# A change to a kernel

A Trainium2 kernel in raw Bass. Each change is traced through the code before it is run; then its result is given, and at the end why.

## The inputs

From the reference program:

~~~python
D_MODEL = 1024
BATCH = 1
SEQ = 256
DEPTH = 1
HEAD_DIM = 64
ROPE_DIM = HEAD_DIM // 4
ROPE_THETA = 500000.0
Q_BLOCK = 128
EPS = 1e-6
NEG_INF = -1e30
FORCED_SCORE = 1e6
NSA_HEADS = 8
NSA_KV_HEADS = 2
NSA_GROUP = NSA_HEADS // NSA_KV_HEADS
CMP_LEN = 32
CMP_STRIDE = 16
CMP_HIDDEN = 128
SLC_BLOCK = 64
SLC_TOPN = 8
WINDOW = 512
DSA_HEADS = 8
KV_LORA = 128
NOPE_DIM = HEAD_DIM - ROPE_DIM
IDX_HEADS = 8
IDX_DIM = 64
IDX_TOPK_MAX = 256
D_FF = ((8 * D_MODEL + 3 * 256 - 1) // (3 * 256)) * 256
IN_SPLITS = (NSA_HEADS * HEAD_DIM,) + (NSA_KV_HEADS * HEAD_DIM,) * 6 + (
    3 * NSA_HEADS, DSA_HEADS * HEAD_DIM, KV_LORA, ROPE_DIM, IDX_HEADS * IDX_DIM, IDX_DIM, IDX_HEADS)
IN_WIDTH = sum(IN_SPLITS)
GRID_W = 64
CTX_LEN = 256
CHUNK = 64
GLA_HEADS = 4
GLA_DK = 64
GLA_DV = 128
GLA_GATE_RANK = 16
GLA_GATE_TAU = 16.0
RET_HEADS = 4
RET_DK = 128
RET_DV = 128
RET_GAMMA_EXP0 = 5
ROPE_BASE = 10000.0
N_EXPERTS = 16
EC_CAPACITY_FACTOR = 2
EXPERT_FF = 1408
N_ADA = 6
def setup_inputs(seed=0):
    out = dict(first_inputs(seed))
    for name, value in second_inputs(seed + 1).items():
        if name != "x":
            out[name + "_2"] = value
    return out
def setup_inputs(seed=0):
    import zlib
    import numpy as np
    out = dict(_drawn_inputs(seed))
    spreads = {}
    factors = {'g_post_mix': 2.863,
     'g_post_ffn': 3.322,
     'cmp_pe': 2.953,
     'cmp_b1': 8.0,
     'cmp_b2': 8.0,
     'g_kv_norm': 3.778,
     'norm1_w_2': 5.189,
     'gla_gate_b_2': 5.672,
     'gla_norm_w_2': 8.0,
     'ret_norm_w_2': 8.0,
     'norm2_w_2': 5.898}
    for name, (base, spread) in spreads.items():
        noise = np.random.default_rng([zlib.crc32(name.encode()), seed]).standard_normal(out[name].shape)
        drawn = base * np.exp(spread * noise) if base else spread * noise
        out[name] = jnp.asarray(drawn.astype(out[name].dtype))
    for name, factor in factors.items():
        out[name] = (out[name] * factor).astype(out[name].dtype)
    return out
~~~

## The kernel

This version passes the check below. Parts that the changes do not touch are left out, as marked.

~~~python
import math
import numpy as np
import concourse.bass as bass
from concourse import mybir
from contextlib import ExitStack
F32 = mybir.dt.float32
U32 = mybir.dt.uint32
R32 = mybir.dt.float32r
ALU = mybir.AluOpType
ACT = mybir.ActivationFunctionType
AX = mybir.AxisListType
# ... lines 12 to 21 stand in the diff
Z_COLS = (1024, 1056)
# ... lines 23 to 27 left out
    for g, (_, w) in enumerate(groups):
# ... lines 29 to 32 left out
DENSE = {"in1": (G_IN1, 8), "out1": (G_OUT, 8), "gu": (G_GU, 8), "dn": (G_OUT, 22), "in2": (G_IN2, 8), "out2": (G_OUT, 8)}
PLAN = {k: dense_plan(*v) for k, v in DENSE.items()}
PLAN_CTX = dense_plan(G_CTX, 8)
def weave(done, counts, needs, main, turns):
    out = []
    while any(done[k] < counts[k] for k in main):
        for k in turns:
            if done[k] < counts[k] and all(done[a] >= n for a, n in needs.get((k, done[k]), ())):
                out.append(k)
                done[k] += 1
    return out
def schedules():
    n = {"p": 3, "f": 40, "0": 18, "1": 18, "i": 24, "d": 7, "c": 14}
    done = dict.fromkeys(n, 0)
    att = weave(done, n, {}, "p", "fp")
    needs = {}
# ... lines 49 to 54 left out
    att += "f" * (n["f"] - done["f"])
    n = {"u": 8, "n": 5}
# ... lines 57 to 67 stand in the diff
def const_table():
# ... lines 69 to 99 left out
    al, bl = a % 64, b % 64
# ... lines 101 to 110 left out
    tt = np.stack([p, p + 128], axis=1)
# ... lines 112 to 117 left out
        at, parts = 0, []
# ... lines 119 to 130 left out
PO = {}
_at = 0
for _n, _w in PCOLS:
    PO[_n] = (_at, _w)
# ... lines 135 to 149 left out
    def sig(self, name, *index):
        engine, lane, *event = name.split()
        key = f"{engine}_{lane}"
        if key not in self.sems:
            self.sems[key] = self.make(f"s_{key}")
        n = self.count[key] = self.count.get(key, 0) + 1
        if event:
            if self.dry:
                assert (name, *index) not in self.value, (name, index)
                self.value[(name, *index)] = n
            assert self.value[(name, *index)] == n, (name, index)
        self.latest[engine] = (self.sems[key], n)
        return self.sems[key], 1
    def at(self, name, *index):
        if self.dry:
            return None, 0
        engine, lane, _ = name.split()
        return self.sems[f"{engine}_{lane}"], self.value[(name, *index)]
# ... lines 168 to 172 left out
    def wait_ge(self, s, v):
        if s is not None and self.met.get(id(s), 0) < v:
            self.met[id(s)] = v
            self.e.wait_ge(s, v)
class Dry:
    def then_inc(self, s, n):
        return self
    def wait_ge(self, s, v):
        pass
# ... lines 182 to 189 left out
def build(nc, D, out, coff):
    ctx = ExitStack()
    with ctx:
# ... lines 193 to 197 left out
        sig, at, prev = book.sig, book.at, book.prev
        ncst = D["consts"].shape[1]
        CT = sb("CT", ncst)
        PT = sb("PT", NPAR)
# ... lines 202 to 207 left out
        ring = sb("ring", NRING)
        arena = sb("arena", ARENA)
        PS = ctx.enter_context(nc.psum_tensor("PS", [128, 8, 512], F32))
        PSF = PS[:, :, :].rearrange("p b n -> p (b n)")
        Xv = X[:, :].rearrange("p (t d) -> p t d", t=2)
        top = [0]
        places = {}
        def al(n):
            o = top[0]
            top[0] += n
            assert top[0] <= ARENA, (top[0], ARENA)
            v = arena[:, o:o + n]
            places[id(v)] = (v, arenaR[:, o:o + n])
            return v
        def rnd(v):
            return places[id(v)][1]
        def two(v):
            return v.rearrange("p (t d) -> p t d", t=2)
        mods2, mc2, affs2, lg = al(2048), al(64), al(48), al(8)
# ... lines 227 to 232 left out
        top[0] = at_start
        pr = al(2 * 2544)
# ... lines 235 to 237 left out
        top[0] = top_pr
        QT, DQT, IQT = al(1024), al(1024), al(1024)
# ... lines 240 to 251 left out
        top[0] = at_start
        Y1, s21, st2 = al(2048), al(8), al(4)
        Y1v = two(Y1)
        top[0] = top_pr
        HH2, gq = al(2048), al(1024)
        SG, SR = arena[:, ARENA - 2048:ARENA - 1024], arena[:, ARENA - 1024:ARENA]
        top[0] = base
        GU, th = al(22 * 256), al(512)
# ... lines 260 to 266 left out
        top[0] = base_c
        Y2, s22, GUH = al(2048), al(8), al(5632)
        Y2v = two(Y2)
        top[0] = bottom2
        hT2 = al(2048)
# ... lines 272 to 274 left out
        junk3, st3 = al(2048), al(4)
        top[0] = base2
        pj = al(2 * 3616)
        pjv = two(pj)
        pjg = al(1024)
        GW2, GBr2 = pjg[:, 0:512], pjg[:, 512:1024]
        OG, OR = pjv[:, :, 512:1024], pjv[:, :, 1568:2080]
# ... lines 282 to 295 stand in the diff
        top[0] = base2
        junkf, st4, YE, AF, s4, AT, m8, MK, RKN = al(2048), al(4), al(4096), al(32), al(8), al(256), al(8), al(32), al(32)
# ... lines 298 to 301 left out
        def C(name, lo=0, hi=None):
            late, o, w = coff[name]
            return (CT2 if late else CT)[:, o + lo:o + (w if hi is None else hi)]
        def PR(name, lo=0, hi=None):
            o, w = PO[name]
# ... lines 307 to 312 stand in the diff
        sinA = C("sinA").rearrange("p (t c) -> p t c", t=2).unsqueeze(2)
        once = {k: sem(f"s_{k}") for k in ("c1", "x", "consts", "par", "ga1m", "ga1f", "ga2m", "ga2f", "b2v", "x2", "gqm", "gqf",
                                           "ctx", "gw", "rlog", "gateb", "consts2", "gw2", "gateb2", "gnorm", "fin", "out")}
        def loaded(name):
            return once[name], 16
# ... lines 318 to 321 left out
        SRC, ORDER = {}, []
# ... lines 323 to 325 left out
        def want_ada(n):
            u = n % 24
            want("ada", n, (D["w_ada"] if n < 24 else D["w_ada_2"])[u], SLOT)
        def want_dense(S, i):
            g, k0, kk = PLAN[S][i]
            n = kk * DENSE[S][0][g][1]
            want(S, i, D["w_" + S][i][:, 0:n], n)
        n_ada = 0
        for n_ada in range(8):
# ... lines 335 to 338 left out
        n_ada = 8
# ... lines 340 to 353 left out
        for k in FFN:
# ... lines 355 to 360 left out
                want("ctx", i, D["w_ctx"][i][:, 0:n], n)
# ... lines 362 to 374 stand in the diff
        for grp in range(4):
# ... lines 376 to 383 left out
                HIGH[S, i] = len(HIGH)
        high_before = {}
        for (S, i), j in HIGH.items():
            high_before[S, i] = next((k for k, v in HIGH.items() if v == j - NHIGH), None)
        PLACE, BEFORE, uses, holder = {}, {}, [0] * (NRAW + NHIGH), [None] * (NRAW + NHIGH)
# ... lines 389 to 395 stand in the diff
            BEFORE[k] = [holder[x] for x in range(s, s + m) if holder[x] is not None]
            for x in range(s, s + m):
                holder[x] = k
        def slot(name, i):
            s, n = PLACE[name, i]
            w = SRC[name, i][1]
            return Slot(ring[:, s * SLOT:s * SLOT + w], ringR[:, s * SLOT:s * SLOT + w], (s_ring[s], 16 * n))
        def high(S, i):
            o = (NRAW + HIGH[S, i] % NHIGH) * SLOT
# ... lines 405 to 410 stand in the diff
                return at("pe cmp mm", i)
# ... lines 412 to 416 left out
        def out_ready(S, g, t):
            last = max(i for i, x in enumerate(PLAN[S]) if x[0] == g)
# ... lines 419 to 424 stand in the diff
            cact, parts = (cact1, ada_parts) if n < 24 else (cact2, ada_parts) if n < 32 else (cact3, ada_parts3)
            return cact.rearrange("p (k m) -> p k m", k=8), parts[:, 256 * (n % 2):256 * (n % 2) + 256]
# ... lines 427 to 433 left out
        def tensor(e):
            w = Waits(e)
            mm = e.matmul
# ... lines 437 to 468 stand in the diff
                    b = banks[k // 2 % len(banks)]
                    w.wait_ge(*at(f"v {S} x0"))
                    w.wait_ge(*at(f"a {S} x1"))
                    for f in free(k):
                        w.wait_ge(*f)
                    for j in (k, k + 1):
                        for t in range(2):
                            i = tr(PS[:, b, 256 * (j % 2) + 128 * t:256 * (j % 2) + 128 * t + 128], two(junk)[:, t, 128 * j:128 * j + 128])
                    i.then_inc(*sig(f"pe {S} tr", k))
                    yield
            def dense(S, xh, xl, bank, free):
                groups, nk = DENSE[S]
                for n, (g, k0, kk) in enumerate(PLAN[S]):
                    wc = groups[g][1]
# ... lines 483 to 730 left out
                def free(g, t):
                    return [at("v nf h", 6), at("a nf h", 4)] if g < 2 else [at("v gu gn", g - 2, t)]
                d = dense("gu", tile(rnd(HH3)), tile(rnd(hT)), lambda g, t: 2 * (g % 2) + t, free)
# ... lines 734 to 740 left out
            def context():
# ... lines 742 to 776 left out
                L, KW = two(CX[:, 0:1024]), CX[:, 1024:2048].rearrange("p (d t n) -> p d t n", d=2, t=2)
# ... lines 778 to 821 left out
            lanes = {"g": ffn(), "c": context()}
            for k in FFN:
# ... lines 824 to 871 stand in the diff
# ... lines 872 to 884 left out
                for d in range(2):
                    for t in range(2):
                        w.wait_ge(*at("v gla ke", 7))
                        w.wait_ge(*at("a gla qs", 7))
                        if d:
                            w.wait_ge(*at("v gla pm", 0, t))
                        for h in range(4):
# ... lines 892 to 899 stand in the diff
                        for d in range(2):
                            w.wait_ge(*at("v gla pm", 1, 1))
                            i = mm(PS[:, 4 + t, 128 * h:128 * h + 128], PM[d][:, 512 * t + 128 * h:512 * t + 128 * h + 128],
                                   pjv[:, t, 512 + 128 * h:640 + 128 * h], start=first, stop=False, skip_group_check=True)
                            first = False
# ... lines 905 to 922 left out
                for k in range(4):
# ... lines 924 to 929 left out
                    if k % 2:
                        i.then_inc(*sig("pe gla ot", k // 2))
# ... lines 932 to 937 stand in the diff
                    for k in range(4):
# ... lines 939 to 946 stand in the diff
                            i.then_inc(*sig("pe ret tr", n, k // 2))
                yield
                for h in range(4):
# ... lines 950 to 958 left out
                    w.wait_ge(*at("v ret pr", h))
# ... lines 960 to 965 stand in the diff
                            mm(PS[:, b, 0:128], p[:, 256 * j + 128 * t:256 * j + 128 * t + 128], pjv[:, j, 2592 + 128 * h:2720 + 128 * h], start=j == 0, stop=j == 1)
                        mm(PS[:, b, 128:384], RQT[:, 256 * h + 128 * t:256 * h + 128 * t + 128], SR[:, 256 * h:256 * h + 256], start=True, stop=True).then_inc(*sig("pe ret o", h, t))
                    yield
                yield
                for k in range(4):
# ... lines 971 to 976 left out
# ... lines 977 to 988 stand in the diff
                pass
# ... lines 990 to 1082 left out
        def vector(e):
            w = Waits(e)
            tt, ts, cp = e.tensor_tensor, e.tensor_scalar, e.tensor_copy
            def stt(o, a, s, b, o0, o1):
                return e.scalar_tensor_tensor(out=o, in0=a, scalar=s, in1=b, op0=o0, op1=o1)
            def chain():
                w.wait_ge(*prev("v"))
            def silu(name, cols, cact, th):
                ov = cact.rearrange("p (k m) -> p k m", k=8)
                m = 32 // len(cols)
                for n, c in enumerate(cols):
                    t8 = th[:, 8 * n:8 * n + 8]
                    w.wait_ge(*at(f"a {name} th", n))
                    stt(t8, t8, 1.0, PR(c), ALU.add, ALU.mult).then_inc(*sig(f"v {name} th", n))
                    chain()
# ... lines 1098 to 1121 stand in the diff
                stt(dst[:, 0:8], mv[:, base_ + 8:base_ + 16, which], 1.0, g, ALU.add, ALU.mult)
                cp(dst[:, 8:16], mv[:, base_:base_ + 8, which]).then_inc(*sig(f"v {S} affine"))
            def norm(S, src, junk, st, banks, aff, dst):
# ... lines 1125 to 1138 left out
            def halves(S, j, hi, lo):
                chain()
                cp(hi, lo[0]).then_inc(*sig(f"v {S} xh", j))
                chain()
                tt(lo[1], lo[0], hi, ALU.subtract).then_inc(*sig(f"v {S} xl", j))
            def pieces(x, o):
                return x[:, o:o + 512], rnd(x)[:, o:o + 512]
            def low(S, n):
                if n < len(PLAN[S]):
                    s = slot(S, n)
                    w.wait_ge(*s.ready)
                    w.wait_ge(*at(f"a {S} hi", n))
                    tt(s.viewr, s.view, high(S, n), ALU.subtract).then_inc(*sig(f"v {S} lo", n))
            def group_end(S, n):
                g, k0, kk = PLAN[S][n]
                return g if k0 + kk == DENSE[S][1] else None
# ... lines 1155 to 1487 left out
            def log_sigmoid(S, dst, x, u):
                chain()
                stt(u, x, -1.0, x, ALU.mult, ALU.max).then_inc(*sig(f"v {S} abs"))
                w.wait_ge(*at(f"a {S} ln"))
                return stt(dst, x, 0.0, u, ALU.min, ALU.subtract)
# ... lines 1493 to 1575 left out
            for t in range(2):
                post("dn", t, Y2v, s22, mods[:, 1024:2048])
# ... lines 1578 to 1584 stand in the diff
            chain()
            for j in range(4):
                cp(rnd(HH4)[:, 512 * j:512 * j + 512], hT2[:, 512 * j:512 * j + 512]).then_inc(*sig("v in2 xh", j))
            w.wait_ge(*at("pe in2 z"))
            chain()
            for j in range(4):
# ... lines 1591 to 1603 stand in the diff
                w.wait_ge(*at("g ret gate", n))
                for t in range(2):
                    for h in range(4):
                        o = O[:, t, 128 * h:128 * h + 128]
# ... lines 1608 to 1633 stand in the diff
                    for t in range(2):
                        w.wait_ge(*at("a gla kn", n))
                        tt(KN[:, d, t, :], EK[n % 2][:, 0:256], pjv[:, t, 256:512], ALU.mult).then_inc(*sig("v gla kn", n))
# ... lines 1637 to 1690 left out
                cp(hT2[:, 0:512], PS[:, 0, :]).then_inc(*sig("v gla ot"))
                yield
            def retention():
# ... lines 1694 to 1704 stand in the diff
                        tt(tv[:, 0], x1, cb, ALU.mult)
# ... lines 1706 to 1739 left out
                for t in range(2):
# ... lines 1741 to 1744 left out
                    ts(sv[:, 0, t, :], sv[:, 0, t, :], 1.0 / 128, None, ALU.mult).then_inc(*sig("v ret"))
                    chain()
                    tt(o4, o4, sv[:, 0, t, :].unsqueeze(2).broadcast_to([128, 4, 128]), ALU.subtract).then_inc(*sig("v ret mean", t))
# ... lines 1748 to 1765 stand in the diff
                w.wait_ge(*out_ready("out2", 1, t))
# ... lines 1767 to 1841 left out
        def scalar(e):
# ... lines 1843 to 1846 left out
            def chain():
                w.wait_ge(*prev("a"))
# ... lines 1849 to 1860 stand in the diff
            def norm(S, src, junk, st, banks, aff, dst, free=()):
# ... lines 1862 to 1868 left out
                for k in range(0, 8, 2):
                    if k % 4 == 0:
# ... lines 1871 to 1874 left out
                        else:
                            for j in (k, k + 1):
                                i = act(dst[:, 256 * j:256 * j + 256], PS[:, b, 256 * (j % 2):256 * (j % 2) + 256], ACT.Identity,
                                        scale=aff[:, j:j + 1], bias=aff[:, 8 + j:9 + j])
                            i.then_inc(*sig(f"a {S} h", k))
                    yield
            def top_half(S, n):
                if n < len(PLAN[S]):
                    s = slot(S, n)
                    w.wait_ge(*s.ready)
                    if high_before[S, n] is not None:
                        w.wait_ge(*used(*high_before[S, n]))
                    act(high(S, n), s.view, ACT.Copy).then_inc(*sig(f"a {S} hi", n))
            def group_end(S, n):
                g, k0, kk = PLAN[S][n]
                return g if k0 + kk == DENSE[S][1] else None
# ... lines 1891 to 2061 left out
            def log_sigmoid(S, u):
                w.wait_ge(*at(f"v {S} abs"))
                act(u, u, ACT.Exp, scale=-1.0).then_inc(*sig(f"a {S} exp"))
                chain()
                act(u, u, ACT.Ln, bias=1.0).then_inc(*sig(f"a {S} ln"))
            def context():
# ... lines 2068 to 2093 left out
                KW = CX[:, 1024:2048].rearrange("p (d t n) -> p d t n", d=2, t=2)
# ... lines 2095 to 2112 left out
            lanes = {"g": ffn(), "c": context()}
# ... lines 2114 to 2127 left out
            w.wait_ge(*at("v ctx pre", 1))
# ... lines 2129 to 2149 stand in the diff
                    w.wait_ge(*ready[t])
                    for h in range(4):
                        chain()
# ... lines 2153 to 2165 stand in the diff
                for d in range(2):
# ... lines 2167 to 2187 left out
                yield
# ... lines 2189 to 2199 stand in the diff
                for h in range(4):
                    act(DM[:, 512 * h:512 * h + 512], C("Rm"), ACT.Exp, scale=lg[:, 4 + h:5 + h])
                    act(TH[:, 512 * h:512 * h + 512], C("Rp"), ACT.Exp, scale=lg[:, h:h + 1]).then_inc(*sig("a ret dm", h))
                yield
                yield
# ... lines 2205 to 2212 stand in the diff
                        w.wait_ge(*at("v ret ga"))
                        act(GAr, GAr, ACT.Exp).then_inc(*sig("a ret ga"))
                    yield
                    yield
                    yield
# ... lines 2218 to 2231 stand in the diff
            for t in range(2):
# ... lines 2233 to 2260 left out
        def gpsimd(e):
            w = Waits(e)
            def chain():
                w.wait_ge(*prev("g"))
# ... lines 2265 to 2289 left out
            for h in range(4):
                dm, t_ = DM[:, 512 * h:512 * h + 512], TH[:, 512 * h:512 * h + 512]
                w.wait_ge(*at("a ret dm", h))
                e.tensor_tensor(dm, dm, t_, ALU.mult).then_inc(*sig("g ret"))
# ... lines 2294 to 2299 stand in the diff
                    th_, gg = TH[:, 512 * (2 * n + t):512 * (2 * n + t) + 512], pjv[:, t, c0:c0 + 512]
                    w.wait_ge(*at("a ret th", n, t))
                    e.tensor_scalar(th_, th_, 0.5, 0.5, ALU.mult, ALU.add).then_inc(*sig("g ret"))
                    chain()
                    e.tensor_tensor(gg, gg, th_, ALU.mult).then_inc(*sig("g ret"))
# ... lines 2305 to 2314 stand in the diff
            w.wait_ge(*at("a nr sq", 1))
# ... lines 2316 to 2319 left out
        def sync(e):
            w = Waits(e)
            for k in ORDER:
                s, _ = PLACE[k]
# ... lines 2324 to 2354 left out
        c0, n = groups[g]
# ... lines 2356 to 2374 left out
    gate, up = I["w_gate_up"][0][:, 0:2816], I["w_gate_up"][0][:, 2816:]
    gu = [x[:, f:f + 256] for f in range(0, 2816, 256) for x in (gate, up)]
# ... lines 2377 to 2436 left out
~~~

## The check

Each version is built for the chip and then run in the instruction-level simulator with its race detector on. The run must end, and the outputs must be finite and agree with the reference within bounds. A version can fail by a data race, a semaphore race, a deadlock, NaN or inf, wrong values, a read of memory that it has not written, or a refusal by the build. The simulator fills memory that was never written with NaN and refuses most reads of bytes that still belong to an earlier tile.

## Change 1, to the kernel above

~~~diff
--- before.py
+++ after.py
@@ -12,10 +12,11 @@
 SLOT = 2048
 NRAW = 9
 NHIGH = 3
+KEPT = 4
 EPS = 1e-6
 NEG = -1e30
 G_IN1 = [(0, 512), (512, 512), (1024, 512), (1536, 512), (2048, 496)]
-G_IN2 = [(0, 512), (512, 512), (1056, 512), (1568, 512), (2080, 512), (2592, 512), (3104, 512)]
+G_IN2 = [(0, 512), (1568, 512), (2080, 512), (512, 512), (2592, 512), (3104, 512), (1056, 512)]
 G_CTX = [(256, 256), (512, 512), (2080, 512), (2592, 512)]
 G_GU = [(512 * g, 512) for g in range(11)]
 G_OUT = [(0, 512), (512, 512)]
@@ -57,11 +58,10 @@
     nf = list("un") + ["u"] * 7 + ["n"] * 4
     n = {"g": 23, "c": 22}
     ffn = weave(dict.fromkeys(n, 0), n, {}, "gc", "gc")
-    n2 = list("un") + ["u"] * 9 + ["n"] * 4
-    n = {"f": 22, "g": 17, "r": 17}
-    done = dict.fromkeys(n, 0)
-    gla = weave(done, n, {}, "gr", "fgr")
-    gla += "f" * (n["f"] - done["f"])
+    n2 = list("uuunuuuunnnn") + ["u"] * 10
+    n = {"w": 14, "g": 16, "r": 17, "t": 2}
+    needs = {("g", 1): [("w", 3)], ("g", 10): [("w", 9)], ("r", 0): [("w", 6)], ("r", 5): [("w", 11)], ("t", 0): [("w", 12)], ("t", 1): [("w", 14)]}
+    gla = weave(dict.fromkeys(n, 0), n, needs, "wgrt", "wgrt")
     return att, nf, ffn, n2, gla
 ATT, NF, FFN, N2, GLA = schedules()
 LATE = ("Mf", "Mb", "mskf", "mskb", "Rp", "Rm", "cosR", "sinR", "H4")
@@ -282,14 +282,16 @@
         after_pj = top[0]
         HH4 = al(2048)
         top[0] = after_pj
-        RQT, RKT = al(1024), al(1024)
+        top[0] = after_pj + 2048
         SGN = [al(32), al(32)]
         KEf = al(2048)
         Lf, QEf, QS, GAr = al(1024), al(1024), al(64), al(16)
         GZx = al(256)
         assert top[0] <= ARENA - 2048
-        scr = ring[:, NRAW * SLOT:(NRAW + NHIGH) * SLOT]
-        TH, DM, tmpG, gn = scr[:, 0:2048], scr[:, 2048:4096], scr[:, 4096:5120], scr[:, 5120:6144]
+        scr = ring[:, KEPT * SLOT:NRAW * SLOT]
+        TH, DM, RQT, RKT = scr[:, 0:2048], scr[:, 2048:4096], scr[:, 4096:5120], scr[:, 5120:6144]
+        gqT, gkT, PM1, tmpG = scr[:, 6144:6656], scr[:, 6656:7168], scr[:, 7168:8192], scr[:, 8192:9216]
+        EK = [scr[:, 9216:9728], scr[:, 9728:10240]]
         top[0] = after_pj + 2048
         Y3, HH5, HH6 = al(2048), al(1024), al(1024)
         Y3v = two(Y3)
@@ -307,6 +309,7 @@
             return PT[:, o + lo:o + (w if hi is None else hi)]
         ada_parts3, cact3, th3 = PR("wuk"), PR("wuv", 0, 256), PR("wuv", 256, 272)
         GWc, GBrc = PR("wuk"), PR("wuv")
+        gn = PT[:, PO["wuk"][0]:PO["wuk"][0] + 1024]
         GZW = PR("wz").rearrange("p (k n) -> p k n", k=8)
         ident = C("ident")
         cosA = C("cosA").rearrange("p (t c) -> p t c", t=2).unsqueeze(2)
@@ -362,13 +365,13 @@
             seen[k] += 1
         for i in range(len(PLAN["dn"])):
             want_dense("dn", i)
-        for j in range(5):
+        for j in range(16):
             want_ada(n_ada + j)
-        n_ada += 5
-        for i in range(len(PLAN["in2"])):
+            if j in (2, 4):
+                want_dense("in2", j // 2 - 1)
+        first_in2 = len(ORDER)
+        for i in range(2, len(PLAN["in2"])):
             want_dense("in2", i)
-        for j in range(11):
-            want_ada(n_ada + j)
         for i in range(len(PLAN["out2"])):
             want_dense("out2", i)
         first_moe = len(ORDER)
@@ -389,7 +392,10 @@
         for k, j in HIGH.items():
             holder[NRAW + j % NHIGH] = k
         for n, k in enumerate(ORDER):
-            s = n % NRAW if n < first_moe else 2 * ((n - first_moe + (first_moe % NRAW + 1) // 2) % ((NRAW + NHIGH) // 2))
+            if n == first_moe:
+                for x in range(KEPT, NRAW):
+                    holder[x] = ("mixer", None)
+            s = n % NRAW if n < first_in2 else (n - first_in2) % KEPT if n < first_moe else (4, 6, 2, 0, 8, 10)[(n - first_moe) % 6]
             m = 1 if n < first_moe else 2
             uses[s] += 1
             PLACE[k] = (s, uses[s])
@@ -405,6 +411,8 @@
             g, k0, kk = PLAN[S][i]
             return ringR[:, o:o + kk * DENSE[S][0][g][1]]
         def used(name, i):
+            if name == "mixer":
+                return at("pe ret ot", 1)
             if name == "ada":
                 return at("pe ada mm", i)
             if name == "w1c":
@@ -419,6 +427,8 @@
             return at(f"pe {S} slot", last) if t else at(f"pe {S} t0", g)
         def tile(x):
             return lambda k, t: x[:, 256 * k + 128 * t:256 * k + 128 * t + 128]
+        def ada_bank(n):
+            return 6 if n > 31 and n % 2 == 0 else 7
         def ada_names(n):
             return ("ada1", "ba1", mc, mods) if n < 24 else ("ada2" if n < 32 else "ada3", "ba2", mc2, mods2)
         def ada_bufs(n):
@@ -437,32 +447,43 @@
             def tr(o, i):
                 k = i.shape[0]
                 return e.transpose(o, i, ident[0:k, 0:k])
-            def ada(n):
+            def ada_mm(n):
                 name = ada_names(n)[0]
-                cact, part = ada_bufs(n)
-                s = slot("ada", n)
+                cact, _ = ada_bufs(n)
+                s, b = slot("ada", n), ada_bank(n)
                 wv = s.view.rearrange("p (k n) -> p k n", k=8)
                 w.wait_ge(*s.ready)
                 w.wait_ge(*at(f"v {name} cact"))
                 if n:
-                    w.wait_ge(*at("v ada out", n - 1))
+                    w.wait_ge(*at("v ada out", n - 1 if n < 33 else n - 2))
                 for k in range(8):
                     j = k % 4
-                    i = mm(PS[32 * j:32 * j + 32, 7, 0:256], cact[:, k, :], wv[:, k, :], start=k < 4, stop=k >= 4, tile_position=(0, 32 * j))
+                    i = mm(PS[32 * j:32 * j + 32, b, 0:256], cact[:, k, :], wv[:, k, :], start=k < 4, stop=k >= 4, tile_position=(0, 32 * j))
                 i.then_inc(*sig("pe ada mm", n))
-                yield
+            def ada_out(n):
+                _, part = ada_bufs(n)
+                b = ada_bank(n)
                 w.wait_ge(*loaded("consts"))
                 w.wait_ge(*at("a ada acc", n))
                 if ada_row(n) is not None:
-                    i = mm(PS[:, 7, 256:512], C("selb"), part, start=True, stop=True)
+                    i = mm(PS[:, b, 256:512], C("selb"), part, start=True, stop=True)
                 else:
                     for c in range(2):
-                        i = mm(PS[:, 7, 256 + 2 * c:258 + 2 * c], part[:, 128 * c:128 * c + 128], C("selc"), start=True, stop=True)
+                        i = mm(PS[:, b, 256 + 2 * c:258 + 2 * c], part[:, 128 * c:128 * c + 128], C("selc"), start=True, stop=True)
                 i.then_inc(*sig("pe ada out", n))
-                yield
             def adas(first, last):
                 for n in range(first, last):
-                    yield from ada(n)
+                    ada_mm(n)
+                    yield
+                    ada_out(n)
+                    yield
+            def adas_ahead(first, last):
+                for n in range(first, last + 1):
+                    if n < last:
+                        ada_mm(n)
+                    if n > first:
+                        ada_out(n - 1)
+                    yield
             def norm(S, junk, banks, free):
                 yield
                 for k in range(0, 8, 2):
@@ -824,48 +845,49 @@
                 next(lanes[k])
             for _ in dense("dn", tile(rnd(GUH)), tile(rnd(GU)), lambda g, t: 2 * t + g, lambda g, t: [at("v gu gn", 10, 0), at("v gu gn", 10, 1)]):
                 pass
-            lanes = {"u": adas(32, 37), "n": norm("n2", junk3, (4, 5, 6), lambda k: [at("a gu gt", 10), at("a ctx sr", 3), at("v ctx sr", 2)] if k < 6 else [at("a n2 h", 0)])}
+            lanes = {"u": adas_ahead(32, 48), "n": norm("n2", junk3, (4, 5), lambda k: [at("a gu gt", 10), at("a ctx sr", 3), at("v ctx sr", 2)] if k < 4 else [at("a n2 h", 0) if k == 4 else at("v n2 h", 2)])}
             for k in N2:
                 next(lanes[k])
             w.wait_ge(*at("v n2 h", 6))
             w.wait_ge(*at("a n2 h", 4))
+            w.wait_ge(*at("v ada out", 46))
             for k in range(8):
                 i = mm(PS[0:32, 6, 0:256], GZW[:, k, :], hT2[:, 256 * k:256 * k + 256], start=k == 0, stop=k == 7)
             i.then_inc(*sig("pe in2 z"))
-            for _ in dense("in2", tile(rnd(HH4)), tile(rnd(hT2)), lambda g, t: 2 * (g % 2) + t,
-                           lambda g, t: [at("v dn y", 0), at("v dn y", 1)] if g < 2 else [at("v in2 ev" if t else "a in2 ev", g - 2)]):
-                pass
+            def w_in2():
+                def free(g, t):
+                    if g:
+                        return [at("v in2 ev" if t else "a in2 ev", g - 1)]
+                    return [at("v ada out", 47) if t else at("v dn y", 1)]
+                yield from dense("in2", tile(rnd(HH4)), tile(rnd(hT2)), lambda g, t: 7 if t else 2, free)
             def gla():
-                gqT, gkT = hT2[:, 0:512], hT2[:, 512:1024]
+                w.wait_ge(*loaded("gw2"))
+                w.wait_ge(*at("v in2 z"))
+                w.wait_ge(*at("v dn y", 1))
+                for t in range(2):
+                    mm(PS[:, t, :], GZx[0:32, 128 * t:128 * t + 128], GW2[0:32, :], start=True, stop=True).then_inc(*sig("pe gla pre", t))
+                yield
                 w.wait_ge(*loaded("consts2"))
                 w.wait_ge(*at("a in2 ev", 0))
                 w.wait_ge(*at("v in2 ev", 0))
-                w.wait_ge(*at("a in2 ev", 6))
-                w.wait_ge(*at("v in2 ev", 6))
+                w.wait_ge(*at("v gla pre", 1))
                 for n, c0 in enumerate((0, 256)):
                     for k in range(2):
                         for t in range(2):
                             i = tr(PS[:, n, 256 * k + 128 * t:256 * k + 128 * t + 128], pjv[:, t, c0 + 128 * k:c0 + 128 * k + 128])
                     i.then_inc(*sig("pe gla qk", n))
                 yield
-                yield
-                w.wait_ge(*loaded("gw2"))
-                w.wait_ge(*at("v in2 z"))
-                for t in range(2):
-                    w.wait_ge(*at("v gla gq"))
-                    w.wait_ge(*at("a gla gk"))
-                    mm(PS[:, t, :], GZx[0:32, 128 * t:128 * t + 128], GW2[0:32, :], start=True, stop=True).then_inc(*sig("pe gla pre", t))
-                yield
                 L = two(Lf)
                 KN = pjv[:, :, 0:512].rearrange("p t (d n) -> p d t n", d=2)
                 KE = KEf.rearrange("p (d h t) -> p d h t", d=2, h=4)
                 QE = QEf.rearrange("p (d c t) -> p d c t", d=2, c=2)
-                PM = [Lf, hT2[:, 0:1024]]
+                PM = [Lf, PM1]
                 n = 0
                 for d in range(2):
                     M = C("Mf") if d == 0 else C("Mb")
                     for t in range(2):
                         w.wait_ge(*at("v gla L"))
+                        w.wait_ge(*(at("a gla gk") if n else at("v gla gq")))
                         if n > 1:
                             w.wait_ge(*at("a gla kn", n - 2))
                         mm(PS[:, n % 2, 0:256], M, L[:, t, 256 * d:256 * d + 256], start=True, stop=True).then_inc(*sig("pe gla kn", n))
@@ -892,8 +914,8 @@
                             i = mm(PS[:, t, 128 * h:128 * h + 128], KE[:, d, h, 128 * t:128 * t + 128], QE[:, d, h // 2, 128 * t:128 * t + 128], start=True, stop=True)
                         i.then_inc(*sig("pe gla sc", d, t))
                     yield
-                w.wait_ge(*at("v n2 h", 6))
-                w.wait_ge(*at("a n2 h", 4))
+                w.wait_ge(*at("a in2 ev", 3))
+                w.wait_ge(*at("v in2 ev", 3))
                 for t in range(2):
                     first = True
                     for h in range(4):
@@ -932,6 +954,8 @@
                 yield
             def retention():
                 yield
+                w.wait_ge(*at("v dn y", 1))
+                w.wait_ge(*at("v in2 z"))
                 yield
                 for n, c0 in enumerate((1568, 2080)):
                     w.wait_ge(*at("v ret ro", 1, 1))
@@ -939,8 +963,6 @@
                         b = 3 if k < 2 else 6
                         if n and k % 2 == 0:
                             w.wait_ge(*(at("v ret tr", 0) if k == 0 else at("a ret tr", 0)))
-                        elif k % 2 == 0:
-                            w.wait_ge(*(at("v in2 z") if k else at("v in2 ev", 5)))
                         for t in range(2):
                             i = tr(PS[:, b, 256 * (k % 2) + 128 * t:256 * (k % 2) + 128 * t + 128], pjv[:, t, c0 + 128 * k:c0 + 128 * k + 128])
                         if k % 2:
@@ -960,6 +982,8 @@
                     p = pjv[:, h % 2, 2080:2592]
                     for t in range(2):
                         b = 6 if t else 3
+                        w.wait_ge(*at("a in2 ev", 4))
+                        w.wait_ge(*at("v in2 ev", 4))
                         if h and t:
                             w.wait_ge(*at("v ret o", h - 1, 1))
                         for j in range(2):
@@ -977,12 +1001,14 @@
                     if k % 2:
                         i.then_inc(*sig("pe ret ot", k // 2))
                 yield
-            lanes = {"f": adas(37, 48), "g": gla(), "r": retention()}
+            def gate_tanh():
+                yield
+                yield
+            lanes = {"w": w_in2(), "g": gla(), "r": retention(), "t": gate_tanh()}
             for k in GLA:
                 next(lanes[k])
             hh2 = [tile(rnd(HH5)), tile(rnd(HH6))]
-            ll2 = [tile(rnd(hT2)), tile(rnd(RKT))]
-            for _ in dense("out2", lambda k, t: hh2[k // 4](k % 4, t), lambda k, t: ll2[k // 4](k % 4, t), lambda g, t: 2 * t + g,
+            for _ in dense("out2", lambda k, t: hh2[k // 4](k % 4, t), tile(rnd(hT2)), lambda g, t: 2 * t + g,
                            lambda g, t: [at("v gla ot"), at("a gla ot"), at("v ret ot"), at("a ret ot")]):
                 pass
             for _ in norm("nr", junkf, (4, 5, 6, 7), lambda k: [at("v ada out", 47)]):
@@ -1098,24 +1124,32 @@
                     i = ts(ov[:, :, n * m:n * m + m], t8.unsqueeze(2).broadcast_to([128, 8, m]), 0.5, None, ALU.mult)
                     i.then_inc(*sig(*((f"v {name} cact",) if n == len(cols) - 1 else (f"v {name} part", n))))
             def ada(n):
+                yield
+                ada_out(n)
+                yield
+            def ada_out(n):
                 _, bias, mcol, mrow = ada_names(n)
-                yield
+                b = ada_bank(n)
                 w.wait_ge(*at("pe ada out", n))
                 r = ada_row(n)
                 if r is not None:
                     w.wait_ge(*loaded(("ga1m", "ga1f") [r.start // 1024] if n < 24 else ("ga2m", "ga2f")[r.start // 1024]))
-                    i = tt(mrow[:, r], PS[:, 7, 256:512], mrow[:, r], ALU.add)
+                    i = tt(mrow[:, r], PS[:, b, 256:512], mrow[:, r], ALU.add)
                 else:
                     w.wait_ge(*loaded("c1" if n < 24 else "par"))
                     for z in range(2):
                         c = 2 * (n % 24) + z
                         m = 2 * (c if c < 16 else c - 8)
-                        i = ts(mcol[:, m:m + 2], PS[:, 7, 256 + 2 * z:258 + 2 * z], PR(bias, c, c + 1), None, ALU.add)
+                        i = ts(mcol[:, m:m + 2], PS[:, b, 256 + 2 * z:258 + 2 * z], PR(bias, c, c + 1), None, ALU.add)
                 i.then_inc(*sig("v ada out", n))
-                yield
             def adas(first, last):
                 for n in range(first, last):
                     yield from ada(n)
+            def adas_ahead(first, last):
+                for n in range(first, last + 1):
+                    if n > first:
+                        ada_out(n - 1)
+                    yield
             def affine(S, mcol, base_, which, g, dst):
                 mv = mcol.rearrange("p (n c) -> p n c", c=2)
                 chain()
@@ -1578,7 +1612,7 @@
             silu("ada3", ("c2", "cx"), cact3, th3)
             low("in2", 0)
             low("in2", 1)
-            lanes = {"u": adas(32, 37), "n": norm("n2", Xv, junk3, st3, (4, 5, 6), affs2[:, 0:16], hT2)}
+            lanes = {"u": adas_ahead(32, 48), "n": norm("n2", Xv, junk3, st3, (4, 5), affs2[:, 0:16], hT2)}
             for k in N2:
                 next(lanes[k])
             w.wait_ge(*at("a n2 h", 4))
@@ -1591,13 +1625,18 @@
                 c = slice(512 * j, 512 * j + 512)
                 tt(rnd(hT2)[:, c], hT2[:, c], rnd(HH4)[:, c], ALU.subtract).then_inc(*sig("v in2 xl", j))
             cp(GZx[0:32, :], PS[0:32, 6, 0:256]).then_inc(*sig("v in2 z"))
-            for n in range(len(PLAN["in2"])):
-                low("in2", n + 2)
-                g = group_end("in2", n)
-                if g is not None:
-                    c0, wc = G_IN2[g]
-                    w.wait_ge(*out_ready("in2", g, 1))
-                    cp(pjv[:, 1, c0:c0 + wc], PS[:, 2 * (g % 2) + 1, 0:wc]).then_inc(*sig("v in2 ev", g))
+            def w_in2():
+                for n in range(len(PLAN["in2"])):
+                    low("in2", n + 2)
+                    g = group_end("in2", n)
+                    if g is not None:
+                        c0, wc = G_IN2[g]
+                        w.wait_ge(*out_ready("in2", g, 1))
+                        cp(pjv[:, 1, c0:c0 + wc], PS[:, 7, 0:wc]).then_inc(*sig("v in2 ev", g))
+                    if n == 13:
+                        low("out2", 0)
+                        low("out2", 1)
+                    yield
             def head_norm(S, n, O, c0):
                 sv = SGN[n].rearrange("p (a t h) -> p a t h", a=4, t=2)
                 w.wait_ge(*at(f"g {S} rs"))
@@ -1608,26 +1647,23 @@
                         i = stt(o, o, sv[:, 2, t, h:h + 1], pjv[:, t, c0 + 128 * h:c0 + 128 * h + 128], ALU.mult, ALU.mult)
                 i.then_inc(*sig(f"v {S} hn"))
             def gla():
-                gqT, gkT = hT2[:, 0:512], hT2[:, 512:1024]
-                EK = [hT2[:, 1024:1536], hT2[:, 1536:2048]]
+                L = two(Lf)
+                w.wait_ge(*loaded("gateb2"))
+                for t in range(2):
+                    w.wait_ge(*at("pe gla pre", t))
+                    tt(L[:, t, :], PS[:, t, :], GBr2, ALU.add).then_inc(*sig("v gla pre", t))
+                log_sigmoid("glag", Lf, Lf, QEf).then_inc(*sig("v gla"))
+                chain()
+                ts(Lf, Lf, 1.0 / 16.0, None, ALU.mult).then_inc(*sig("v gla L"))
+                yield
                 w.wait_ge(*loaded("consts2"))
                 w.wait_ge(*at("pe gla qk", 0))
                 cp(gqT, PS[:, 0, :]).then_inc(*sig("v gla gq"))
                 yield
-                yield
-                L = two(Lf)
-                w.wait_ge(*loaded("gateb2"))
-                for t in range(2):
-                    w.wait_ge(*at("pe gla pre", t))
-                    tt(L[:, t, :], PS[:, t, :], GBr2, ALU.add).then_inc(*sig("v gla pre", t))
-                log_sigmoid("glag", Lf, Lf, QEf).then_inc(*sig("v gla"))
-                chain()
-                ts(Lf, Lf, 1.0 / 16.0, None, ALU.mult).then_inc(*sig("v gla L"))
-                yield
                 KE = KEf.rearrange("p (d h t) -> p d h t", d=2, h=4)
                 QE = QEf.rearrange("p (d c t) -> p d c t", d=2, c=2)
                 KN = pjv[:, :, 0:512].rearrange("p t (d n) -> p d t n", d=2)
-                PM = [Lf, hT2[:, 0:1024]]
+                PM = [Lf, PM1]
                 QSv = QS.rearrange("p (d c n) -> p d c n", d=2, c=2)[:, :, :, 0:8]
                 n = 0
                 for d in range(2):
@@ -1694,11 +1730,11 @@
                 cosR = C("cosR").rearrange("p (t c) -> p t c", t=2)
                 sinR = C("sinR").rearrange("p (t c) -> p t c", t=2)
                 w.wait_ge(*loaded("consts2"))
-                w.wait_ge(*at("a in2 ev", 6))
-                for t in range(2):
-                    for n, (c0, tmp) in enumerate(((1568, RKT), (2080, tmpG))):
+                w.wait_ge(*at("a in2 ev", 2))
+                for t in range(2):
+                    for n, c0 in enumerate((1568, 2080)):
                         x = pjv[:, t, c0:c0 + 512].rearrange("p (h d) -> p h d", h=4)
-                        tv = tmp.rearrange("p (f h c) -> p f h c", f=4, h=4)
+                        tv = tmpG.rearrange("p (f h c) -> p f h c", f=4, h=4)
                         cb, sbn = (v[:, t].unsqueeze(1).broadcast_to([128, 4, 64]) for v in (cosR, sinR))
                         x1, x2 = x[:, :, 0:64], x[:, :, 64:128]
                         chain()
@@ -1748,18 +1784,18 @@
                 yield
                 head_norm("ret", 1, OR, 3104)
                 w.wait_ge(*at("pe ret ot", 0))
-                cp(RKT[:, 0:512], PS[:, 3, :]).then_inc(*sig("v ret ot"))
-                yield
-            lanes = {"f": adas(37, 48), "g": gla(), "r": retention()}
+                cp(hT2[:, 1024:1536], PS[:, 3, :]).then_inc(*sig("v ret ot"))
+                yield
+            def gate_tanh():
+                yield
+                yield
+            lanes = {"w": w_in2(), "g": gla(), "r": retention(), "t": gate_tanh()}
             for k in GLA:
                 next(lanes[k])
             affine("nr", mc2, 16, 0, PR("n2"), affs2[:, 16:32])
-            low("out2", 0)
-            low("out2", 1)
             for j in range(4):
                 w.wait_ge(*at("a gla ot" if j < 2 else "a ret ot"))
-                x = pieces(hT2, 512 * j) if j < 2 else pieces(RKT, 512 * j - 1024)
-                halves("out2", j, rnd(HH5 if j < 2 else HH6)[:, 512 * (j % 2):512 * (j % 2) + 512], x)
+                halves("out2", j, rnd(HH5 if j < 2 else HH6)[:, 512 * (j % 2):512 * (j % 2) + 512], pieces(hT2, 512 * j))
             for n in range(4):
                 low("out2", n + 2)
             for t in range(2):
@@ -1849,12 +1885,19 @@
             def silu(name, cols, th):
                 for n, c in enumerate(cols):
                     act(th[:, 8 * n:8 * n + 8], PR(c), ACT.Tanh, scale=0.5).then_inc(*sig(f"a {name} th", n))
-            def ada(n):
+            def ada_acc(n):
                 _, part = ada_bufs(n)
                 w.wait_ge(*at("pe ada mm", n))
-                act(part, PS[:, 7, 0:256], ACT.Copy).then_inc(*sig("a ada acc", n))
-                yield
-                yield
+                act(part, PS[:, ada_bank(n), 0:256], ACT.Copy).then_inc(*sig("a ada acc", n))
+            def ada(n):
+                ada_acc(n)
+                yield
+                yield
+            def adas_ahead(first, last):
+                for n in range(first, last + 1):
+                    if n < last:
+                        ada_acc(n)
+                    yield
             def adas(first, last):
                 for n in range(first, last):
                     yield from ada(n)
@@ -2129,21 +2172,26 @@
             silu("ada3", ("c2", "cx"), th3)
             top_half("in2", 0)
             top_half("in2", 1)
-            lanes = {"u": adas(32, 37), "n": norm("n2", Xv, junk3, st3, (4, 5, 6), affs2[:, 0:16], hT2, [at("v dn x", 0), at("v dn x", 1)])}
+            lanes = {"u": adas_ahead(32, 48), "n": norm("n2", Xv, junk3, st3, (4, 5), affs2[:, 0:16], hT2, [at("v dn x", 0), at("v dn x", 1)])}
             for k in N2:
                 next(lanes[k])
             w.wait_ge(*at("pe n2 tr", 6))
             load("gw2", GW2[0:32, :], D["gate_w"])
             load("gateb2", GBr2, row("gateb"))
-            for n in range(len(PLAN["in2"])):
-                top_half("in2", n + 2)
-                g = group_end("in2", n)
-                if g is not None:
-                    c0, wc = G_IN2[g]
-                    w.wait_ge(*out_ready("in2", g, 0))
-                    act(pjv[:, 0, c0:c0 + wc], PS[:, 2 * (g % 2), 0:wc], ACT.Copy).then_inc(*sig("a in2 ev", g))
-            w.wait_ge(*at("pe in2 slot", len(PLAN["in2"]) - 1))
+            w.wait_ge(*at("pe ada out", 47))
             load("gnorm", gn, row("gnorm"))
+            def w_in2():
+                for n in range(len(PLAN["in2"])):
+                    top_half("in2", n + 2)
+                    g = group_end("in2", n)
+                    if g is not None:
+                        c0, wc = G_IN2[g]
+                        w.wait_ge(*out_ready("in2", g, 0))
+                        act(pjv[:, 0, c0:c0 + wc], PS[:, 2, 0:wc], ACT.Copy).then_inc(*sig("a in2 ev", g))
+                    if n == 13:
+                        top_half("out2", 0)
+                        top_half("out2", 1)
+                    yield
             def squares(S, n, O, T1, ready):
                 sv = SGN[n].rearrange("p (a t h) -> p a t h", a=4, t=2)
                 for t in range(2):
@@ -2153,13 +2201,10 @@
                         i = act(T1[:, 0:128], O[:, t, 128 * h:128 * h + 128], ACT.Square, accum_out=sv[:, 1, t, h:h + 1])
                         i.then_inc(*sig(*((f"a {S} sq",) if t and h == 3 else (f"a {S}",))))
             def gla():
-                gkT = hT2[:, 512:1024]
-                EK = [hT2[:, 1024:1536], hT2[:, 1536:2048]]
+                log_sigmoid("glag", QEf)
+                yield
                 w.wait_ge(*at("pe gla qk", 1))
                 act(gkT, PS[:, 1, :], ACT.Copy).then_inc(*sig("a gla gk"))
-                yield
-                yield
-                log_sigmoid("glag", QEf)
                 yield
                 QSv = QS.rearrange("p (d c n) -> p d c n", d=2, c=2)[:, :, :, 0:8]
                 n = 0
@@ -2189,11 +2234,13 @@
                 w.wait_ge(*at("pe gla ot", 1))
                 act(hT2[:, 512:1024], PS[:, 1, :], ACT.Copy).then_inc(*sig("a gla ot"))
                 yield
-            def gate_tanh(n, c0):
-                for t in range(2):
-                    w.wait_ge(*at("g ret dm", 2 * n + t))
-                    w.wait_ge(*at("v in2 ev", 6))
-                    act(TH[:, 512 * (2 * n + t):512 * (2 * n + t) + 512], pjv[:, t, c0:c0 + 512], ACT.Tanh, scale=0.5).then_inc(*sig("a ret th", n, t))
+            def gate_tanh():
+                for n, c0, g in ((1, 3104, 5), (0, 1056, 6)):
+                    for t in range(2):
+                        w.wait_ge(*at("g ret dm", 2 * n + t))
+                        w.wait_ge(*at("v in2 ev", g))
+                        act(TH[:, 512 * (2 * n + t):512 * (2 * n + t) + 512], pjv[:, t, c0:c0 + 512], ACT.Tanh, scale=0.5).then_inc(*sig("a ret th", n, t))
+                    yield
             def retention():
                 w.wait_ge(*loaded("consts2"))
                 w.wait_ge(*at("v ctx lg"))
@@ -2205,8 +2252,6 @@
                 for n in range(2):
                     w.wait_ge(*at("pe ret tr", n, 1))
                     act((RQT, RKT)[n][:, 512:1024], PS[:, 6, :], ACT.Copy).then_inc(*sig("a ret tr", n))
-                gate_tanh(1, 3104)
-                gate_tanh(0, 1056)
                 yield
                 for h in range(4):
                     if h == 0:
@@ -2218,14 +2263,12 @@
                 squares("ret", 1, OR, RQT[:, 0:128], [at("v ret mean", 0), at("v ret mean", 1)])
                 yield
                 w.wait_ge(*at("pe ret ot", 1))
-                act(RKT[:, 512:1024], PS[:, 6, :], ACT.Copy).then_inc(*sig("a ret ot"))
-                yield
-            lanes = {"f": adas(37, 48), "g": gla(), "r": retention()}
+                act(hT2[:, 1536:2048], PS[:, 6, :], ACT.Copy).then_inc(*sig("a ret ot"))
+                yield
+            lanes = {"w": w_in2(), "g": gla(), "r": retention(), "t": gate_tanh()}
             for k in GLA:
                 next(lanes[k])
-            w.wait_ge(*at("v ret pr", 3))
-            w.wait_ge(*at("g ret gate", 0))
-            for n in range(6):
+            for n in range(2, 4):
                 top_half("out2", n)
             for _ in norm("nr", Xv, junkf, st4, (4, 5, 6, 7), affs2[:, 16:32], hT2, [at("v out2 x", 0), at("v out2 x", 1)]):
                 pass
@@ -2294,6 +2337,10 @@
                 chain()
                 e.tensor_tensor(dm[:, 0:128], dm[:, 0:128], ident, ALU.add)
                 e.tensor_tensor(dm[:, 384:512], dm[:, 384:512], ident, ALU.add).then_inc(*sig("g ret dm", h))
+            w.wait_ge(*at("pe gla qe", 7))
+            w.wait_ge(*at("v gla ke", 7))
+            e.memset(Lf, 0.0)
+            e.memset(PM1, 0.0).then_inc(*sig("g gla pm"))
             w.wait_ge(*loaded("gnorm"))
             for n, c0 in ((1, 3104), (0, 1056)):
                 for t in range(2):
@@ -2305,10 +2352,6 @@
                     chain()
                     i = e.tensor_tensor(gg, gg, gn[:, 512 * n:512 * n + 512], ALU.mult)
                     i.then_inc(*sig(*(("g ret gate", n) if t else ("g ret",))))
-            w.wait_ge(*at("pe gla qe", 7))
-            w.wait_ge(*at("v gla ke", 7))
-            e.memset(Lf, 0.0)
-            e.memset(hT2[:, 0:1024], 0.0).then_inc(*sig("g gla pm"))
             for S, n in (("gla", 0), ("ret", 1)):
                 w.wait_ge(*at(f"a {S} sq"))
                 rstd(S, dst=SGN[n][:, 16:24], ms=SGN[n][:, 8:16], d=128)
~~~

### Trace

1. Hunks in order.
- Constants: `KEPT = 4`; `G_IN2` is reordered, with widths unchanged.
- `schedules`: N2 has new u/n counts. GLA lanes become w 14, g 16, r 17, t 2, with needs.
- Arena and scratch: RQT and RKT leave the arena, while TH, DM, RQT, RKT, gqT, gkT, PM1, tmpG and EK sit in raw ring slots 4..8. `gn` moves into the wuk and wuv parameters.
- `ORDER`: sixteen ada loads, with in2 0 and in2 1 placed among them, then in2 2.. and out2.
- Placement: `n % NRAW` before `first_in2`, then modulo 4; the MoE pattern changes and a "mixer" holder is added.
- `used` gains "mixer"; `ada_bank` alternates banks 6 and 7 above n = 31.
- Tensor: `ada_mm`/`ada_out`, `adas_ahead(32, 48)`, in2 as a generator on banks 2 and 7, gla/retention waits.
- Vector and scalar: the same lanes; the low/high halves of out2 0 and 1 are made at n == 13; the ret result goes into hT2.
- gpsimd: the memsets move ahead of the gates.

2. Lane counts. The N2 list `"uuunuuuunnnn"` has 7 u and 5 n, plus 10 u: 17 u and 5 n. `adas_ahead(32, 48)` runs n = 32..48, which is 17 yields. The tensor norm yields once and then for k = 0, 2, 4, 6: five. Both agree.

3. GLA needs. A slot holds 2048 columns and a 512-wide group of 8 k-tiles takes two slots, so in2 has 14 slots. Group 0 (q, k) ends at w 2, below the needed 3. Groups 1 and 2 (1568, 2080) end at w 6, as r 0 needs. Group 3 (512) ends at w 8, below 9. Group 4 (2592) ends at w 10, below 11. Groups 5 and 6 end at 12 and 14, as t needs. The column map closes.

4. ada banks 6 and 7. `ada_mm(32)` writes bank 6 and waits for `v ada out` 31; 33 writes bank 7 and also waits for 31; 34 writes bank 6 after out 32. The part buffer is `n % 2`: `ada_acc(34)` follows mm 34, which waited for out 32, hence the read of part by `pe ada out` 32 is over. The norm uses banks 4 and 5 only. GZW writes bank 6 after `v ada out` 46, the last even ada. No conflict is found here.

5. The ring. Before this hunk come five ada loads, all of in2, then eleven ada loads. Tensor consumed ada 32..36, in2, then 37..47 inside the GLA lanes, so loading order matched use order. The new loop is `for j in range(16): want_ada(n_ada + j)` with `if j in (2, 4): want_dense("in2", j // 2 - 1)`. The lane calls put n_ada at 32 here. Relative positions:
- 0, 1, 2: ada 32, 33, 34
- 3: in2 0
- 4, 5: ada 35, 36
- 6: in2 1
- 7..17: ada 37..47

That is 18 entries, exactly two laps of nine slots, since all lie before `first_in2` and use `s = n % NRAW`.

6. Who holds the slot on the second lap? Position 12 shares its slot with position 3. Position 12 is j = 10, ada 42. Position 15 is j = 13, ada 45, and shares with position 6, in2 1. So `BEFORE[k] = [holder[x] ...]` gives ada 42 the entry ("in2", 0) and ada 45 the entry ("in2", 1). The offset of the first entry modulo 9 does not affect this.

7. When is in2 0 released? Is its raw slot perhaps finished once split? `low` does `tt(s.viewr, s.view, high(S, n), ALU.subtract)`: the low half is written back into the same raw slot, so TensorE must still read it. The dense branch of `used` is left out, and so is the sync loop body that turns BEFORE into waits. `top_half` calls `used(*high_before[S, n])` to protect the high half, which only TensorE's dense pass reads, so for a dense key `used` must name a TensorE event of that pass, of the kind `pe in2 slot`.

8. Where does tensor issue in2 slot 0? After the dn loop comes `for k in N2: next(lanes[k])`, with all of `adas_ahead(32, 48)` inside it. It issues `ada_mm(42)` with `w.wait_ge(*s.ready)`. Only afterwards come `w.wait_ge(*at("v ada out", 46))`, the GZW matmuls, and the GLA lanes whose `w_in2` holds dense("in2"). Tensor's stream is in order, so in2 slot 0 is behind ada 42.

9. Trip by hand. First trips: ada 32..34 load in lap one, in2 0 and in2 1 load, and both `top_half`/`low` pairs run before the N2 lanes. Middle: ada 35..41 at positions 4, 5 and 7..11. Those at 9, 10 and 11 reuse the slots of ada 32, 33 and 34, released by `pe ada mm`, so they load. Then ada 42: sync waits for the TensorE use of in2 0; TensorE waits at `s.ready` of ada 42. Neither can move. Sync issues in ORDER, so ada 43..47 stay unloaded behind it.

10. Can another engine break the ring? Vector in `adas_ahead` waits for `pe ada out` 42, scalar for `pe ada mm` 42. Neither posts a tensor in2 event. A lagging wait does not help either: `v ada out` 46 needs ada 46, which loads later still. The cycle is closed on every schedule.

11. Could an earlier placement trouble hit first? Vector and scalar wait for in2 0 and 1 before the N2 lanes. Their positions 3 and 6 fall on slots last held by earlier work, dn loads by the printed order, which tensor consumes before this point. That does not block.

12. Remaining places, briefly. The last nine entries before `first_in2` are ada 39..47, so slots 4..8 would be free once the adas end. DM and TH writes come after the N2 lanes on scalar, which waits for `pe ada out` 47. `gn` is loaded after that same event, past the final read of `ada_parts3`. The gpsimd memsets wait for `v gla ke` 7 before writing Lf and PM1, and `pe gla qe` 7 likewise. The out2 halves at n == 13 need high slots used by in2 11 and 12, already issued. The arena move allocates 2048 where RQT and RKT took 2048, so space is unchanged.

13. Weighing. No build fault or earlier race appears in the printed lines. The load of ada 42 needs in2 slot 0 consumed, and that consumption stands after ada 42 in TensorE's order. Only the text of the dense branch of `used` and of the sync waits is unseen, and an absent wait there would instead overwrite live weights. The forecast is that the run stops with sync, tensor, scalar and vector waiting on each other.

Verdict before the run: it deadlocks (chance of passing: 4 in 100).

### Result

The version deadlocked.

~~~text
DeadlockException: Deadlock detected!
simulate(): machine quiescent with 29 timeline(s) still parked — deadlock:
  core 0 I-1261: parked on SemWait { wait: SyncWait { sync_type: semaphore, id: 134, ant_name: Some("s_pe_ada"), wait_mode: sem_ge_imm, wait_value: Some(84), wait_reg: None }, receive_overhead_ns: 8 }
  core 0 I-246: parked on SemWait { wait: SyncWait { sync_type: semaphore, id: 150, ant_name: Some("s_pe_in2"), wait_mode: sem_ge_imm, wait_value: Some(2), wait_reg: None }, receive_overhead_ns: 0 }
  core 0 I-2669: parked on SemWait { wait: SyncWait { sync_type: semaphore, id: 134, ant_name: Some("s_pe_ada"), wait_mode: sem_ge_imm, wait_value: Some(85), wait_reg: None }, receive_overhead_ns: 7 }
[cut]
~~~

## Trying a fix

Steps 8 and 9 found this. `s_pe_in2` 2 is in2 slot 0, after `pe in2 z`, likely awaited by sync. `s_pe_ada` 84 is `pe ada mm` 42, scalar's wait in I-1261 or vector's neighbour; 85 is `pe ada out` 41, vector's. Both stand behind the unloaded ada 42.

~~~diff
--- before.py
+++ after.py
@@ -368,6 +368,7 @@
         for j in range(16):
             want_ada(n_ada + j)
-            if j in (2, 4):
-                want_dense("in2", j // 2 - 1)
+            if j == 8:
+                want_dense("in2", 0)
+                want_dense("in2", 1)
         first_in2 = len(ORDER)
         for i in range(2, len(PLAN["in2"])):
~~~

The in2 loads move to positions 9 and 10, within the last nine entries, so no ada reuses their slots. They replace ada 32 and 33, which TensorE consumes before needing a vector or scalar result of the new lane; position 11 would be too late. The count stays 18. Their slots may lie under the scratch, but its first writes follow TensorE work behind in2 1. An unseen later fault is the main risk. Chance of passing: 77 in 100.

The patched version failed with a data race.

~~~text
RaceCondition: Single-core race (core 0)
READ(arena) without proper synchronization with prior op WRITE(arena) which is Activation instruction #351, but this READ is only synchronized with Activation instructions through #350.
Prior Instruction I-1374 : ACT Activation wait:S[s_pe_in2]>=18 out=[dt.float32@arena_set+9116:[[23161, 128], [1, 512]]] in=[dt.float32@PS_set+1024:[[4096, 128], [1, 512]], 0, 1, 0] func=ActivationFunctionType.Copy  update:S[s_a_in2]++1
Current Instruction I-1377 : ACT Activation wait:S[s_v_in2]>=29 out=[dt.float32@ring_set+9216:[[24576, 128], [1, 512]]] in=[dt.float32@arena_set+9116:[[23161, 128], [1, 512]], 0, 0.5, 0] func=ActivationFunctionType.Tanh  update:S[s_a_ret]++1
~~~

### A second try, on top of the first

The first fault is gone: the run passed the ada loads and reached the GLA lanes, where a race it hid now shows. I-1374 is scalar's own copy of in2 group 5. With `pe in2 z` first and three signals per group, 18 on `s_pe_in2` is `t0` of group 5. I-1377 is the first tanh of `gate_tanh`, t = 0 at column 3104, reading that copy's output. Its wait, `s_v_in2` 29, covers vector's t = 1 half only. Before the change, TensorE's transposes ran after `a in2 ev` 6, so scalar's wait for `pe ret tr` carried its completion. The change lets them start after group 2 and gives `gate_tanh` only `v in2 ev`. Queue order does not make the copy's data visible. The reader must wait for `a in2 ev` of its group; the one line also covers group 6.

~~~diff
--- before.py
+++ after.py
@@ -2240,4 +2240,5 @@
                     for t in range(2):
                         w.wait_ge(*at("g ret dm", 2 * n + t))
+                        w.wait_ge(*at("a in2 ev", g))
                         w.wait_ge(*at("v in2 ev", g))
                         act(TH[:, 512 * (2 * n + t):512 * (2 * n + t) + 512], pjv[:, t, c0:c0 + 512], ACT.Tanh, scale=0.5).then_inc(*sig("a ret th", n, t))
~~~

The tanh now follows completion of scalar's copy for t = 0 and vector's for t = 1. The needs put t 0 after w 12 and t 1 after w 14, so each awaited copy is already issued on scalar and the wait cannot deadlock. No count or space changes. Tensor and vector readers of groups 0 to 4 already wait for both halves or follow such a wait, and gpsimd follows the tanh. A further hidden race in the moved scratch is the remaining risk. Chance of passing: 82 in 100.

The patched version passed the check.

The run confirms that both faults are gone; the patched version was not run on a chip. The patch cures them, giving up some lead: the first two in2 loads, and the splits before N2, now wait for ada 32 and 33. No other place needing mending shows. In the first try, "or vector's neighbour" is false: vector waits for `pe ada out`, so 84 is scalar's. In the second, `gate_tanh` also waits for `g ret dm`. The sync wait was a guess. What the second try says of the other readers of groups 0 to 4 rests in part on left-out lines.

## Why change 1 failed

Two rules decide. By the code, a load may not wait for a reader that stands in its queue behind that load's own use; before the change, load order matched use order. By the Trainium skill's page on VectorE, AWS's compiler treats a read of what the same engine wrote as needing a semaphore, so queue order does not cover scalar's read. A chip would hang at the first: the skill's hang page names unsatisfiable semaphore waits. That was not run.

The trace in hindsight. The forecast was right. Steps 5, 6 and 8 decided it.

Step 10 is false in one detail: "Vector in `adas_ahead` waits for `pe ada out` 42". Vector is parked on out 41, because `ada_mm(42)` precedes `ada_out(41)` and out 42 comes later. Step 7 is also false in one detail: the high half is not read by TensorE's dense pass alone, since VectorE's `low` reads `high(S, n)` in the line that step quotes. Its conclusion about `used` stands.

Steps 7 and 9 rested on the left-out dense branch of `used` and the left-out sync waits. The parked wait on `s_pe_in2` supports both, though the message does not name the engine. The second clash, ada 45 on in2 1, was not reached in that run.

Step 12 passed over `gate_tanh`. The deadlock hid a race there: scalar reads its own copy of in2 group 5 with no wait for it. Group 6 had no such wait in `gate_tanh` either; whether a wait in the left-out lines covered it is not shown.

To carry over. When loads are reordered through a round-robin ring, list which earlier load holds each slot, and check that its last reader is issued before the consumer of the load that replaces it. Loads fetched early but used late are the ones to test first. When a late wait is replaced by an earlier one, check also every read that it covered indirectly, an engine's reads of its own output included.
